# A change to a kernel

A Trainium2 kernel in raw Bass for eight cores. Each change is traced through the code before it is run; then its result is given, and at the end why.

## The inputs

From the reference program:

~~~python
D_MODEL = 1024
BATCH = 32
SEQ = 2048
DEPTH = 1
HEAD_DIM = 64
N_HEADS = D_MODEL // HEAD_DIM
NSA_HEADS = N_HEADS // 2
SB_HEADS = N_HEADS - NSA_HEADS
NSA_KV_GROUPS = 2
NSA_REP = NSA_HEADS // NSA_KV_GROUPS
CMP_BLOCK = 32
CMP_STRIDE = 16
CMP_HIDDEN = 256
SEL_BLOCK = 64
SEL_TOP = 8
SEL_QBLK = 32
WINDOW = 512
QBLK = 128
N_BUCKETS = 32
MAX_DISTANCE = 128
D_FF = 2816
CONV_WIDTH = 3
EPS = 1e-6
NEG_INF = -1e30
FORCED_BONUS = 1e6
NSA_WIDTH = NSA_HEADS * HEAD_DIM
SB_WIDTH = SB_HEADS * HEAD_DIM
KV_WIDTH = NSA_KV_GROUPS * HEAD_DIM
GATE_WIDTH = NSA_HEADS * 3
IN_SPLIT_SIZES = (NSA_WIDTH, KV_WIDTH, KV_WIDTH, KV_WIDTH, KV_WIDTH, KV_WIDTH, KV_WIDTH,
                  GATE_WIDTH, SB_WIDTH, SB_WIDTH, SB_WIDTH)
IN_COLS = sum(IN_SPLIT_SIZES)
def setup_inputs(seed: int = 0) -> dict:
    key = jax.random.key(seed)
    ks = jax.random.split(key, 24)
    f32 = jnp.float32
    L = DEPTH
    def normal(k, shape, scale):
        return jax.random.normal(k, shape, f32) * scale
    def gain(k, shape):
        return 1.0 + 0.02 * jax.random.normal(k, shape, f32)
    return {
        'x': normal(ks[0], (BATCH, SEQ, D_MODEL), 1.0),
        'norm1_w': gain(ks[1], (L, D_MODEL)),
        'w_in': normal(ks[2], (L, D_MODEL, IN_COLS), D_MODEL ** -0.5),
        'cmp_pos_k': normal(ks[3], (L, CMP_BLOCK, HEAD_DIM), 0.1),
        'cmp_pos_v': normal(ks[4], (L, CMP_BLOCK, HEAD_DIM), 0.1),
        'cmp_k_w1': normal(ks[5], (L, CMP_BLOCK * HEAD_DIM, CMP_HIDDEN), (CMP_BLOCK * HEAD_DIM) ** -0.5),
        'cmp_k_w2': normal(ks[6], (L, CMP_HIDDEN, HEAD_DIM), CMP_HIDDEN ** -0.5),
        'cmp_v_w1': normal(ks[7], (L, CMP_BLOCK * HEAD_DIM, CMP_HIDDEN), (CMP_BLOCK * HEAD_DIM) ** -0.5),
        'cmp_v_w2': normal(ks[8], (L, CMP_HIDDEN, HEAD_DIM), CMP_HIDDEN ** -0.5),
        'gate_b': normal(ks[9], (L, GATE_WIDTH), 0.01),
        'nsa_out_norm_w': gain(ks[10], (L, NSA_WIDTH)),
        'sb_out_norm_w': gain(ks[11], (L, SB_WIDTH)),
        'w_out': normal(ks[12], (L, D_MODEL, D_MODEL), D_MODEL ** -0.5),
        'norm2_w': gain(ks[13], (L, D_MODEL)),
        'w_up': normal(ks[14], (L, D_MODEL, 2 * D_FF), D_MODEL ** -0.5),
        'conv_w': normal(ks[15], (L, CONV_WIDTH, 2 * D_FF), CONV_WIDTH ** -0.5),
        'conv_b': normal(ks[16], (L, 2 * D_FF), 0.01),
        'w_down': normal(ks[17], (L, D_FF, D_MODEL), D_FF ** -0.5),
        'rel_bias': normal(ks[18], (N_BUCKETS, NSA_HEADS), 0.1),
        'final_norm_w': gain(ks[19], (D_MODEL,)),
    }
~~~

## The kernel

This version passes the check below. Parts that the changes do not touch are left out, as marked.

~~~python
import numpy as np
from contextlib import ExitStack
import concourse.bass as bass
import concourse.mybir as mybir
from concourse.bass_utils import run_bass_kernel_spmd
F32 = mybir.dt.float32
BF16 = mybir.dt.bfloat16
AF = mybir.ActivationFunctionType
ALU = mybir.AluOpType
AX = mybir.AxisListType
T = 2048
D = 1024
DFF = 2816
NCORE = 8
NEG = -30000.0
EPS = 1e-6
ENGS = ['pe', 'act', 'dve', 'pool', 'sp']
CH = 4096
NWS = 5
class Task:
    def __init__(self, eng, prio, grp, cost, r, w, ops):
        self.eng, self.prio, self.grp, self.cost, self.r, self.w, self.ops = eng, prio, grp, cost, r, w, ops
        self.nbytes = 0
def _hpush(h, x):
    h.append(x)
    i = len(h) - 1
    while i > 0:
        p = (i - 1) // 2
        if h[p] <= h[i]:
            break
        h[p], h[i] = h[i], h[p]
        i = p
# ... lines 33 to 130 left out
class Sched:
    def __init__(self):
        self.prog = {e: [] for e in ENGS}
        self.cnt = {e: 0 for e in ENGS}
        self.seen = {e: {} for e in ENGS}
        self.lastw = {}
        self.readers = {}
        self.dcnt = {}
        self.targets = {e: set() for e in ENGS}
        self.rec = None
        self.prio = 0.0
        self.grp = 0
    def _collect(self, r, w):
        deps = set()
        for k in r:
            deps.update(self.lastw.get(k, ()))
        for k in w:
            deps.update(self.lastw.get(k, ()))
            deps.update(self.readers.get(k, ()))
        return deps
# ... lines 151 to 165 left out
    def _record(self, opid, r, w):
        for k in r:
            self.readers.setdefault(k, set()).add(opid)
        for k in w:
            self.lastw[k] = {opid}
            self.readers[k] = set()
    def brk(self):
        self.grp += 1
    def fence(self, old, new):
        if self.rec is not None:
            self.rec.append(Task('fence', self.prio, self.grp, 0.0, set(), set(old) | set(new), [(tuple(old), tuple(new))]))
            return
        deps = self._collect((), list(old) + list(new))
        for k in new:
            self.lastw[k] = set(deps)
            self.readers[k] = set()
# ... lines 182 to 197 left out
    def dma(self, eng, out, in_, slot, r=(), w=(), nbytes=262144):
        if self.rec is not None:
            t = Task(eng, self.prio, self.grp, 0.55 if eng == 'pool' else 0.06, set(r), set(w), [(out, in_, slot, r, w)])
            t.nbytes = nbytes
            self.rec.append(t)
            self.brk()
            return
        waits = self._waits(eng, self._collect(r, w))
        n = self.dcnt.get(slot, 0) + 1
        self.dcnt[slot] = n
        src = ('dma', slot)
        self.prog[eng].append((waits, (lambda e, o=out, i=in_: e.dma_start(out=o, in_=i)), (src, n)))
        self._record((src, n), r, w)
    def flush(self):
# ... lines 212 to 236 left out
    def emit(self, nc, st):
        sems = {}
        def getsem(key):
            if key not in sems:
                sems[key] = st.enter_context(nc.semaphore("s%d" % len(sems)))
            return sems[key]
# ... lines 243 to 246 left out
        def wait_of(src, v):
            if isinstance(src, tuple):
                return getsem(src), 16 * v
            k = rank[src][v]
            return getsem((src, k // CH)), k % CH + 1
# ... lines 252 to 266 left out
        def run(name, e):
            for ws, fn, inc in plan[name]:
                for (s, v) in ws:
                    e.wait_ge(s, v)
                if fn is not None:
                    ins = fn(e)
                    if inc is not None:
                        ins.then_inc(inc[0], inc[1])
        block = st.enter_context(nc.Block())
        @block.tensor
        def _(e):
            run('pe', e)
        @block.scalar
        def _(e):
            run('act', e)
        @block.vector
        def _(e):
            run('dve', e)
        @block.gpsimd
        def _(e):
            run('pool', e)
        @block.sync
        def _(e):
            run('sp', e)
class Arena:
    def __init__(self, t, nelem_bf16):
        self.t = t
        self.n = nelem_bf16
        self.off = 0
        self.peak = 0
    def mark(self):
        return self.off
    def release(self, m):
        self.off = m
# ... lines 301 to 322 left out
def _t5_bucket_np(dist):
    n = np.maximum(dist, 0)
    nf = np.maximum(n, 1).astype(np.float32)
    lb = 16 + (np.log(nf / 16.0) / np.log(8.0) * 16.0).astype(np.int32)
    lb = np.minimum(lb, 31)
    return np.where(n < 16, n, lb)
def _win_chunks():
    ch = []
    for c in range(4):
        ch.append(list(range(128 * c, 128 * c + 128)))
    for g in range(2):
        ch.append(list(range(512 + 64 * g, 576 + 64 * g)) + list(range(640 + 64 * g, 704 + 64 * g)))
    ch.append(list(range(768, 896)))
    ch.append(list(range(1024, 1152)))
    for c in range(8):
        ch.append(list(range(1304 + 128 * c, 1304 + 128 * c + 128)))
    return ch
TA_COLS = list(range(896, 1024)) + list(range(1152, 1280)) + list(range(1280, 1304))
TB_COLS = list(range(2328, 2840))
# ... lines 342 to 405 left out
    cp = np.stack([cw[0], cw[1], cw[2], cb], axis=1).reshape(44, 128, 4).transpose(1, 0, 2)
# ... lines 407 to 409 left out
def build_program(nseq):
    nc = bass.Bass("TRN2", target_bir_lowering=False)
    S = Sched()
    dr = {}
    def din(name, shape):
        dr[name] = nc.dram_tensor(name, list(shape), F32, kind="ExternalInput").ap()
        return dr[name]
# ... lines 417 to 448 left out
    out_d = nc.dram_tensor("out", [nseq, T, D], F32, kind="ExternalOutput").ap()
    st = ExitStack()
    NEL = 106000
    arena_t = st.enter_context(nc.sbuf_tensor("arena", [128, NEL], BF16))
    A = Arena(arena_t, NEL)
    PSA = st.enter_context(nc.psum_tensor("ps", [128, 8, 512], F32))
    PS = [PSA[:, i, :] for i in range(8)]
    def psf(b):
        return PS[b]
    def psb(b):
        return PS[b].bitcast(BF16)
    def nel(ap):
        k = 1
        for q_ in ap.shape[1:]:
            k *= q_
        return k
    def mm(out, lhsT, rhs, start, stop, r, w, skip=False, half=False):
        c_ = max(0.07, 0.00043 * nel(out)) * (0.5 if half else 1.0)
        S.op('pe', lambda e, o=out, l=lhsT, rr=rhs, s0=start, s1=stop, sk=skip: e.matmul(o, lhsT=l, rhs=rr, start=s0, stop=s1, skip_group_check=sk), r=r, w=w, cost=c_)
    def tp(out, in_, idn, r, w):
        S.op('pe', lambda e, o=out, i=in_, d=idn: e.transpose(o, i, d), r=r, w=w, cost=0.12)
    def act(out, in_, func, r, w, bias=None, scale=None, accum=None, eng='act'):
        kw = {}
        if bias is not None:
            kw['bias'] = bias
        if scale is not None:
            kw['scale'] = scale
        if accum is not None:
            kw['accum_out'] = accum
        S.op('act', lambda e, o=out, i=in_, f=func, k=kw: e.activation(out=o, in_=i, func=f, **k), r=r, w=w, cost=0.18 + 0.00084 * nel(out) + (0.2 if accum is not None else 0.0))
    def vcost(eng, out, *ins):
        per = 0.0021 if eng == 'pool' else (0.00053 if all(q_.dtype == BF16 for q_ in (out,) + ins) else 0.00106)
        return 0.16 + per * nel(out)
    def tt(eng, out, in0, in1, op, r, w):
        S.op(eng, lambda e, o=out, a=in0, b=in1, p=op: e.tensor_tensor(out=o, in0=a, in1=b, op=p), r=r, w=w, cost=vcost(eng, out, in0, in1))
    def ts(eng, out, in0, s1, s2, op0, op1, r, w):
        if s2 is None:
            S.op(eng, lambda e, o=out, a=in0, s=s1, p=op0: e.tensor_single_scalar(out=o, in_=a, scalar=s, op=p), r=r, w=w, cost=vcost(eng, out, in0))
        else:
            S.op(eng, lambda e, o=out, a=in0, x1=s1, x2=s2, p0=op0, p1=op1: e.tensor_scalar(out=o, in0=a, scalar1=x1, scalar2=x2, op0=p0, op1=p1), r=r, w=w, cost=vcost(eng, out, in0))
    def stt(eng, out, in0, scalar, in1, op0, op1, r, w):
        S.op(eng, lambda e, o=out, a=in0, s=scalar, b=in1, p0=op0, p1=op1: e.scalar_tensor_tensor(out=o, in0=a, scalar=s, in1=b, op0=p0, op1=p1), r=r, w=w, cost=vcost(eng, out, in0))
    def cp(eng, out, in_, r, w):
        if eng == 'act':
            S.op('act', lambda e, o=out, i=in_: e.copy(out=o, in_=i), r=r, w=w, cost=0.18 + 0.00084 * nel(out))
        else:
            S.op(eng, lambda e, o=out, i=in_: e.tensor_copy(out=o, in_=i), r=r, w=w, cost=vcost(eng, out, in_))
    def rsq(vec, scale, key):
        act(vec, vec, AF.Ln, [key], [key], bias=EPS, scale=scale)
        act(vec, vec, AF.Exp, [key], [key], scale=-0.5)
    def run_pipeline(items, lags):
        n = len(items)
        L = max(lags)
        for s_ in range(n + L):
            for j_, lag in enumerate(lags):
                k = s_ - lag
                if 0 <= k < n:
                    items[k][j_]()
    def run_sched(items):
        ev = {}
        for k, stages in enumerate(items):
            for (lag, prio, fn) in stages:
                ev.setdefault(k + lag, []).append((prio, k, len(ev), fn))
        for s_ in sorted(ev):
            for e_ in sorted(ev[s_], key=lambda q: q[:2]):
                e_[3]()
    def memset(eng, ap, val, w):
        S.op(eng, lambda e, a=ap, v=val: e.memset(a, v), r=(), w=w, cost=0.1 + 0.0005 * nel(ap))
    def recip(v, key):
        S.op('dve', lambda e, v=v: e.reciprocal(out=v, in_=v), r=[key], w=[key], cost=0.17 + 0.0011 * nel(v))
    def reduce_add(out, in_, r, w):
        S.op('dve', lambda e, o=out, i=in_: e.tensor_reduce(out=o, in_=i, axis=AX.X, op=ALU.add), r=r, w=w, cost=0.16 + 0.00106 * nel(in_))
    ident = A.alloc([128], BF16)
# ... lines 522 to 527 left out
    strict = A.alloc([128], BF16)
    wincorr = A.alloc([128], BF16)
    band = A.alloc([224], BF16)
    patc = A.alloc([8, 512], BF16)
    addc = A.alloc([16, 32], F32)
    corr = A.alloc([8, 256], BF16)
    vcA = A.alloc([2, 97], BF16)
    b31c = A.alloc([8], F32)
# ... lines 536 to 538 left out
    onormw = A.alloc([512], F32)
    w2k = A.alloc([2, 128], BF16)
    w2v = A.alloc([2, 64], BF16)
    cbrow = A.alloc([256], F32)
# ... lines 543 to 545 left out
    S.rec = []
    S.prio = 1.0
    def ld(eng, dst, src, slot, wkey):
        S.dma(eng, dst, src, slot=slot, r=ld_after, w=wkey if isinstance(wkey, list) else [wkey], nbytes=512 * nel(dst))
    ld_after = []
    vck = [('vc', Q) for Q in range(4)]
    S.prio = -2.0
    ld('pool', ident, cid_d, 'c0', 'ident')
    ld('sp', normw1, n1_d[0:1, :].partition_broadcast(128), 'c10', 'normw1')
    S.prio = 1.0
# ... lines 556 to 558 left out
    def init_late():
        ld_after.append(('ub0', 1))
        S.prio = 1.0
        init_consts()
        S.prio = 0.0
    m0 = A.mark()
    corg = A.alloc([8, 256], F32)
    patg = A.alloc([8, 512], F32)
    cmk = A.alloc([256], F32)
    pmk = A.alloc([512], F32)
    posT = A.alloc([32], BF16)
    posB = A.alloc([32, 64], BF16)
    m0e = A.mark()
    A.release(m0)
    def init_consts():
        ld('sp', b31c, b31_d[0:1, :].partition_broadcast(128), 'c17', 'b31c')
        ld('pool', wincorr, cwc_d, 'c3', 'wincorr')
        ld('pool', band[0:42], cbd_d, 'c4', 'band')
        ld('sp', addc.rearrange("p a b -> p (a b)"), cadd_d, 'c5', 'addc')
        ld('pool', vcA[:, 0, 65:97], covl_d, 'c6', vck)
        ld('pool', vcA[:, 1, 65:97], covl_d, 'c7', vck)
        ld('sp', onormw, on_d[0:1, 0:512].partition_broadcast(128), 'c13', 'onormw')
        ld('pool', w2k.rearrange("p a b -> p (a b)"), w2k_d.rearrange("p a b -> p (a b)"), 'c14', 'w2k')
        ld('pool', w2v.rearrange("p a b -> p (a b)"), w2v_d.rearrange("p a b -> p (a b)"), 'c15', 'w2v')
        ld('pool', posT, posT_d, 'c16', 'posT')
        ld('sp', corg.rearrange("p a b -> p (a b)"), cor_d.rearrange("p a b -> p (a b)"), 'c18', 'corg')
        ld('sp', cmk, ccm_d, 'c23', 'cmk')
        ld('sp', patg[0:42].rearrange("p a b -> p (a b)"), pat_d.rearrange("p a b -> p (a b)"), 'c19', 'patg')
        ld('sp', pmk[0:42], cpm_d, 'c24', 'pmk')
        for h in range(8):
            stt('dve', corr[:, h, :], corg[:, h, :], b31c[:, h:h + 1], cmk, ALU.subtract, ALU.add, ['corg', 'b31c', 'cmk'], ['corr'])
        for h in range(8):
            stt('dve', patc[0:42, h, :], patg[0:42, h, :], b31c[0:42, h:h + 1], pmk[0:42], ALU.subtract, ALU.add, ['patg', 'b31c', 'pmk'], ['patc'])
        cp('dve', posB, posT.unsqueeze(2).to_broadcast([128, 32, 64]), ['posT'], ['posB'])
        S.prio = 2.0
        ld('pool', tri, ctri_d, 'c1', 'tri')
        ld('pool', trix, ctrx_d, 'c20', 'trix')
        ld('pool', strict, cstr_d, 'c2', 'strict')
        ld('sp', identf, cid_d, 'c21', 'identf')
        for e in range(2):
            for f in range(2):
                memset('dve', ones2[64 * e:64 * e + 64, f:f + 1], 1.0 if e == f else 0.0, ['ones2'])
        ld('sp', onormT, onT_d, 'c22', 'onormT')
        ld('sp', convp.rearrange("p a b -> p (a b)"), cp_d.rearrange("p a b -> p (a b)"), 'c9', 'convp')
    S.prio = -1.0
# ... lines 604 to 609 left out
    def w_load(src):
        k = wstate['issued']
        S.dma('pool', ws[k % NWS], src, slot='ws%d' % (k % NWS), w=[('ws', k % NWS)], nbytes=262144)
        wstate['issued'] = k + 1
    def w_issue():
        k = wstate['mlp']
        if k < len(mlp_plan):
            wstate['mlp'] = k + 1
            w_load(mlp_plan[k])
    def w_get():
        k = wstate['next']
        wstate['next'] = k + 1
        assert k < wstate['issued']
        return ws[k % NWS].rearrange("p (a b) -> p a b", a=8), ('ws', k % NWS)
    lo64, hi64 = slice(0, 64), slice(64, 128)
    groups = {}
    def buf(group, shape, dtype, keys):
        o0 = A.off
        ap = A.alloc(shape, dtype)
        groups.setdefault(group, []).append((o0, A.off, list(keys)))
        return ap
    live = [(m0, m0e, ['corg', 'patg', 'cmk', 'pmk', 'posT', 'posB'])]
    def claim(group):
        for (o0, o1, keys) in groups[group]:
# ... lines 634 to 650 left out
    qa = buf('att1', [8, 512], BF16, ['qa', ('qm', 0), ('qm', 1)])
    ksA = buf('att1', [2, 2048], BF16, ['ksM'] + [('ks', Q) for Q in R4])
    kwA = buf('att1', [2, 2, 512], BF16, [('kw', 0), ('kw', 1)])
    kcvcT = buf('att1', [16, 33, 2], BF16, ['kcvc', 'kch'])
    kcmpT = buf('att1', [2, 128], BF16, [('kc', Q) for Q in R4])
# ... lines 656 to 660 left out
    PT = [buf('n', [2, 512], BF16, [('PT', k)]) for k in range(4)]
# ... lines 662 to 685 left out
    geluT = buf('c', [2, 128], BF16, ['geluT'])
# ... lines 687 to 736 left out
    def utb(Q):
        return uTs[1 if Q == 1 else 0]
    def utk(Q):
        return ('uT', 1 if Q == 1 else 0)
    def mixk(Q):
        return [('mix', Q)] + ([('uT', 1)] if Q == 3 else [])
    def fbank(ring):
        pos['f'] += 1
        return ring[pos['f'] % len(ring)]
    def evac(eng, dst, src, scale, rk, wk):
        if eng == 'act':
            act(dst, src, AF.Copy, rk, wk, scale=scale)
        else:
            ts('dve', dst, src, scale, None, ALU.mult, None, rk, wk)
    def chain(bk, n, l_fn, r_fn, rk):
        for dc in range(8):
            if dc == 4:
                S.brk()
                S.prio += 1.0
            mm(psf(bk)[:, 0:n], l_fn(dc), r_fn(dc), dc == 0, dc == 7, rk, [('ps', bk)])
        S.brk()
    def proj_F(Q, ch, ring, engs, parts):
        def go():
            w_load(win_d[ch].rearrange("p a b -> p (a b)"))
            wch, wk = w_get()
            bk = fbank(ring)
            chain(bk, 512, lambda dc: wch[:, dc, :], lambda dc: utb(Q)[:, dc, :], [wk, utk(Q)])
            eng = engs[pos['f'] % len(engs)]
            for (dst, src, scale, keyw) in parts:
                evac(eng, dst, src(psf(bk)), scale, [('ps', bk)], [keyw])
        return go
    def norm1_units(b, Q, ring):
        units = []
        for il in range(4):
            def mk(il=il):
                i = 4 * Q + il
                xb, kx = xb4[il % 2], ('xb4', il % 2)
                ub, ku = ub3[il % 2], ('ub', il % 2)
                if Q < 3:
                    xb, kx = xb0[il % 3], ('xb0', il % 3)
                    ub, ku = ub0[il % 2], ('ub0', il % 2)
                kr = ('rstd', i)
                rc = rstd[:, i:i + 1]
                def go():
                    S.dma('sp', xb, x_d[b, 128 * i:128 * i + 128, :], slot='y%d' % (il % 3 if Q < 3 else 4 + il % 2), w=[kx], nbytes=524288)
                    if Q < 3:
                        act(ub, xb, AF.Square, [kx], [ku, kr], accum=rc)
                    else:
                        tt('dve', xsq, xb, xb, ALU.mult, [kx], ['xsq'])
                        reduce_add(rc, xsq, ['xsq'], [kr])
                    rsq(rc, 1.0 / D, kr)
                    stt('dve', ub, xb, rc, normw1, ALU.mult, ALU.mult, [kx, kr, 'normw1'], [ku])
                    bk = fbank(ring)
                    S.brk()
                    for dc in range(8):
                        tp(psb(bk)[:, dc * 128:(dc + 1) * 128], ub[:, dc * 128:(dc + 1) * 128], ident, [ku, 'ident'], [('ps', bk)])
                    S.brk()
                    cp('dve', utb(Q)[:, :, 128 * il:128 * il + 128], psb(bk).rearrange("p (a b) -> p a b", a=8), [('ps', bk)], [utk(Q)])
                return go
            units.append(mk())
        return units
    def projn_units(Q, ring, engs):
        units = []
        for c in range(4):
            units.append(proj_F(Q, c, ring, engs, [(qa[0:64, 2 * c + e, :], (lambda p, e=e: p[64 * e:64 * e + 64, :]), 0.125, 'qa') for e in range(2)]))
        for g in range(2):
            units.append(proj_F(Q, 4 + g, ring, engs, [(kcvcT[:, :, 1:33, g].rearrange("p j n -> p n j"), (lambda p: p.rearrange("p (n j) -> p n j", j=16)), 1.0, 'kcvc')]))
        units.append(proj_F(Q, 6, ring, engs, [(ksA[0:64, g, 512 * Q:512 * Q + 512], (lambda p, g=g: p[64 * g:64 * g + 64, :]), 1.0, ('ks', Q)) for g in range(2)]))
        units.append(proj_F(Q, 7, ring, engs, [(kwA[0:64, g, Q % 2, :], (lambda p, g=g: p[64 * g:64 * g + 64, :]), 1.0, ('kw', Q % 2)) for g in range(2)]))
        for il in range(4):
            def mk(il=il):
                i = 4 * Q + il
                def go():
                    bk = fbank(ring)
                    chain(bk, 280, lambda dc: utb(Q)[:, dc, 128 * il:128 * il + 128], lambda dc: wta[:, dc, :], ['wta', utk(Q)])
                    cp('dve', vAll[:, i, :, :, 0:64], psf(bk)[:, 0:256].rearrange("p (v g d) -> p v g d", v=2, g=2), [('ps', bk)], [('va', Q)])
                    tt('dve', gT[:, i, :], psf(bk)[:, 256:280], gateb, ALU.add, [('ps', bk), 'gateb'], [('gT', Q)])
                    if il == 3:
                        gv = gT[:, 4 * Q:4 * Q + 4, :]
                        act(gv, gv, AF.Exp, [('gT', Q)], [('gT', Q)], scale=-1.0)
                        ts('dve', gv, gv, 1.0, None, ALU.add, None, [('gT', Q)], [('gT', Q)])
                        recip(gv, ('gT', Q))
                return go
            units.append(mk())
        return units
    def comp_units(Q, ring):
        w1_, w1k = (w1s0, 'w1s0') if Q == 0 else (w1sb, 'w1sb')
        def c0():
            S.dma('pool', w1_.rearrange("p a b -> p (a b)"), w1_d.rearrange("p a b -> p (a b)"), slot=w1k, w=[w1k], nbytes=2097152)
        def c1():
            bk = fbank(ring)
            for i in range(32):
# ... lines 829 to 831 left out
                for kv in range(2):
                    rows = slice(64 * kv, 64 * kv + 64)
                    mm(psf(bk)[rows, 0:256], kcvcT[rows, i % 16, i // 16:i // 16 + 32, :].rearrange("p n g -> p (n g)"), w1_[rows, i, :], i == 0, i == 31, [w1k, 'kcvc', 'kch'], [('ps', bk)], skip=True, half=True)
            S.brk()
            if Q < 3:
                cp('dve', kcvcT[:, :, 0, :], kcvcT[:, :, 32, :], ['kcvc'], ['kch'])
            tt('dve', gx, psf(bk)[:, 0:256], cbrow, ALU.add, [('ps', bk), 'cbrow'], ['gx'])
            tt('dve', gt_, gx, gx, ALU.mult, ['gx'], ['gt'])
# ... lines 840 to 842 left out
            ts('dve', gt_, gt_, 1.0, None, ALU.add, None, ['gt'], ['gt'])
            recip(gt_, 'gt')
            tt('dve', gel, gx, gt_, ALU.mult, ['gx', 'gt'], ['gel'])
        def c2():
            bk = fbank(ring)
            for hcc in range(2):
                tp(psb(bk)[:, 128 * hcc:128 * hcc + 128], gel[:, 128 * hcc:128 * hcc + 128], ident, ['gel', 'ident'], [('ps', bk)])
            S.brk()
            cp('dve', geluT.rearrange("p a b -> p (a b)"), psb(bk)[:, 0:256], [('ps', bk)], ['geluT'])
        def c3():
            bk = fbank(ring)
            for hcc in range(2):
                mm(psf(bk)[0:64, 0:64], w2k[:, hcc, 0:64], geluT[:, hcc, 0:64], hcc == 0, hcc == 1, ['w2k', 'geluT'], [('ps', bk)], skip=True)
            S.brk()
            cp('dve', kcmpT[0:64, :, 32 * Q:32 * Q + 32], psf(bk)[0:64, 0:64].rearrange("p (n g) -> p g n", g=2), [('ps', bk)], [('kc', Q)])
            if Q == 0:
                memset('dve', kcmpT[0:64, :, 0:1], 0.0, [('kc', 0)])
        def c4():
            bk = fbank(ring)
            for g in range(2):
                for hcc in range(2):
                    mm(psf(bk)[0:32, 64 * g:64 * g + 64], geluT[:, hcc, 64 + g:128:2], w2v[:, hcc, :], hcc == 0 and g == 0, hcc == 1, ['w2v', 'geluT'], [('ps', bk)], skip=True)
            S.brk()
            cp('dve', vcA[32 * Q:32 * Q + 32, :, 0:64], psf(bk)[0:32, 0:128].rearrange("p (g d) -> p g d", g=2), [('ps', bk)], [('vc', Q)])
            if Q == 0:
                memset('dve', vcA[0:1, :, 0:64], 0.0, [('vc', 0)])
        return [c0, c1, c2, c3, c4]
    def projs_units(Q, ring, engs):
        def w0():
            S.dma('pool', wtb.rearrange("p a b -> p (a b)"), wtb_d.rearrange("p a b -> p (a b)"), slot='wtb', w=['wtb'], nbytes=1048576)
        units = [w0]
        for il in range(4):
            def mk(il=il):
                i = 4 * Q + il
                def go():
                    bk = fbank(ring)
                    chain(bk, 512, lambda dc: utb(Q)[:, dc, 128 * il:128 * il + 128], lambda dc: wtb[:, dc, :], ['wtb', utk(Q)])
                    cp(engs[pos['f'] % len(engs)], vS[:, i, :], psf(bk), [('ps', bk)], [('vs', Q)])
                return go
            units.append(mk())
        return units
    def projqk_units(Q, hps, ring, engs):
        units = []
        for c in hps:
            units.append(proj_F(Q, 8 + c, ring, engs, [(qsT[:, c, :], (lambda p: p), 0.125, ('qs', c))]))
            units.append(proj_F(Q, 12 + c, ring, engs, [(ksbT[:, c, 512 * Q:512 * Q + 512], (lambda p: p), 1.0, ('kb', Q, c))]))
        return units
    st_ = {'f': 0}
    def zslot():
        pos['z'] += 1
        return 2 * (pos['z'] % 2)
    OB = 4
    okeys = [('ps', 4), ('ps', 5)]
    def finalize(g, rp, branch, Q):
        on, kon = onsa2[g], ('onsa', g)
# ... lines 898 to 900 left out
        OO = PSA[:, OB:OB + 2, :].rearrange("p e (a c) -> p e a c", a=4)
        h0 = 4 * g + 2 * rp
        ts('dve', rd, OO[:, :, :, 64], 1e-30, None, ALU.max, None, okeys, [('rd', f)])
        recip(rd, ('rd', f))
        gv = gT.rearrange("p a (h b) -> p b h a", b=3)[:, branch, h0:h0 + 2, 4 * Q:4 * Q + 4]
        tt('dve', sc, rd, gv, ALU.mult, [('rd', f), ('gT', Q)], [('sc', f)])
        ov = on.rearrange("p (a r) d -> p r a d", a=4)[:, 2 * rp:2 * rp + 2, :, :]
        scb = sc.unsqueeze(3).to_broadcast([128, 2, 4, 64])
        if branch == 0:
            tt('dve', impS[g][:, 2 * rp:2 * rp + 2, :, :], OO[:, :, :, 65:97], rd.unsqueeze(3).to_broadcast([128, 2, 4, 32]), ALU.mult, okeys + [('rd', f)], [('imp', g)])
        if branch == 2:
            tt('dve', ov, OO[:, :, :, 0:64], scb, ALU.mult, okeys + [('sc', f)], [kon])
        else:
            tt('dve', tm, OO[:, :, :, 0:64], scb, ALU.mult, okeys + [('sc', f)], [('tm', f)])
            tt('dve', ov, ov, tm, ALU.add, [('tm', f), kon], [kon])
    def topk(g, Q, ring):
# ... lines 917 to 919 left out
        for tl in range(4):
            S.op('dve', lambda e, tl=tl, sc_=sc_: e.max(out=top8[:, tl, :], in_=sc_[:, tl, :]), r=[ksc], w=['top8'], cost=0.2)
        ts('dve', thr, top8[:, :, 7], -5e29, None, ALU.max, None, ['top8'], ['thr'])
        tt('dve', negm[g], sc_, thr.unsqueeze(2).to_broadcast([128, 4, 32]), ALU.is_lt, [ksc, 'thr'], [('negm', g)])
        bk = fbank(ring)
        S.brk()
        for tl in range(4):
            tp(psb(bk)[0:32, tl * 128:tl * 128 + 128], negm[g][:, tl, :], ident, [('negm', g), 'ident'], [('ps', bk)])
        S.brk()
        cp('dve', qa[64:96, 4 * g:4 * g + 4, :], psb(bk)[0:32, 0:512].unsqueeze(1).to_broadcast([32, 4, 512]), [('ps', bk)], [('qm', g)])
    def headnorm(g, Q, ring):
        on, kon = onsa2[g], ('onsa', g)
# ... lines 932 to 935 left out
        tt('dve', nmb[g], sqt.rearrange("p (a r) d -> p a (r d)", a=4),
           onormw[:, 256 * g:256 * g + 256].unsqueeze(1).to_broadcast([128, 4, 256]), ALU.mult, ['sqt', 'onormw'], [('nm', g)])
        bk = fbank(ring)
        S.brk()
        for cc in range(2):
            for tl in range(4):
                tp(psb(bk)[:, 512 * cc + 128 * tl:512 * cc + 128 * tl + 128], nmb[g][:, tl, 128 * cc:128 * cc + 128], ident, [('nm', g), 'ident'], [('ps', bk)])
        S.brk()
        cp('act', mixT[:, 2 * g:2 * g + 2, 512 * Q:512 * Q + 512], psb(bk).rearrange("p (a b) -> p a b", a=2), [('ps', bk)], mixk(Q))
    def at(p0, lag):
        S.brk()
        S.prio = p0 + lag
    def cmp_item(Q, g, rp, k_, ring):
        def go(p0):
            zb = zslot()
            zk = [('ps', zb), ('ps', zb + 1)]
            pt, pk = PT[k_ % 4], ('PT', k_ % 4)
            nv = 32 * Q + 32
            hh = [4 * g + 2 * rp, 4 * g + 2 * rp + 1]
            kck = [('kc', q_) for q_ in range(Q + 1)]
            at(p0, 0)
            for e in range(2):
                mm(psf(zb + e)[0:nv, :], kcmpT[0:64, g, 0:nv], qa[0:64, hh[e], :], True, False, kck + ['qa'], [zk[e]])
            for e in range(2):
                mm(psf(zb + e)[0:nv, :], band[0:42, 96 - 32 * Q:96 - 32 * Q + nv], patc[0:42, hh[e], :], False, True, ['band', 'patc'], [zk[e]])
            act(pt[0:nv], PSA[0:nv, zb:zb + 2, :], AF.Exp, zk, [pk])
            at(p0, 2)
            for e in range(2):
                O = psf(OB + e).rearrange("p (a c) -> p a c", a=4)
                for tl in range(4):
                    mm(O[:, tl, 0:97], pt[0:nv, e, 128 * tl:128 * tl + 128], vcA[0:nv, g, :], tl == 0, tl == 3, [pk] + [('vc', q_) for q_ in range(Q + 1)], [okeys[e]], skip=True)
            at(p0, 2)
            finalize(g, rp, 0, Q)
            if rp == 1:
                at(p0, 4)
                topk(g, Q, ring)
        return go
    def att_item(Q, g, rp, branch, segs, first, last, k_, ring):
        def go(p0):
            zb = zslot()
            zk = [('ps', zb), ('ps', zb + 1)]
            pt, pk = PT[k_ % 4], ('PT', k_ % 4)
            hh = [4 * g + 2 * rp, 4 * g + 2 * rp + 1]
            lo = 128 * min(sg[1] for sg in segs)
            hi = 128 * (max(sg[2] for sg in segs) + 1)
            at(p0, 0)
            for e in range(2):
                ops = []
                for (c, t0, t1) in segs:
                    if branch == 1:
                        kT, kk = ksA[0:96, g, 128 * c:128 * c + 128], [('ks', c // 4), 'ksM']
                    else:
                        kT, kk = kwA[0:96, g, c // 4 % 2, 128 * (c % 4):128 * (c % 4) + 128], [('kw', c // 4 % 2)]
                    ops.append((kT, qa[0:96, hh[e], 128 * t0:128 * t1 + 128], 128 * t0, 128 * t1 + 128, kk + ['qa', ('qm', g)]))
                for (c, t0, t1) in segs:
                    a0, a1 = max(t0, c - 4 * Q), min(t1, c + 1 - 4 * Q)
                    if a0 <= a1:
                        o0 = a0 + 4 * Q - c
                        ops.append((ident, corr[:, hh[e], 128 * o0:128 * o0 + 128 * (a1 - a0 + 1)], 128 * a0, 128 * a1 + 128, ['ident', 'corr']))
                    if branch == 2 and t0 <= c + 4 - 4 * Q <= t1:
                        tw = c + 4 - 4 * Q
                        ops.append((ident, wincorr, 128 * tw, 128 * tw + 128, ['ident', 'wincorr']))
                for n_, (l_, r_, c0, c1, kk) in enumerate(ops):
                    mm(psf(zb + e)[:, c0:c1], l_, r_, n_ == 0, n_ == len(ops) - 1, kk, [zk[e]], skip=True)
            act(pt[:, :, lo:hi], PSA[:, zb:zb + 2, lo:hi], AF.Exp, zk, [pk])
            at(p0, 2)
            st0 = first
            for e in range(2):
                O = psf(OB + e).rearrange("p (a c) -> p a c", a=4)
                st1 = st0
                for (c, t0, t1) in segs:
                    for tl in range(t0, t1 + 1):
                        mm(O[:, tl, 0:65], pt[:, e, 128 * tl:128 * tl + 128], vAll[:, c, 0 if branch == 1 else 1, g, :], st1, False, [pk, ('va', c // 4)], [okeys[e]], skip=True)
                        st1 = False
            if last:
                at(p0, 2)
                finalize(g, rp, branch, Q)
                if branch == 1 and rp == 1:
                    at(p0, 6)
                    headnorm(g, Q, ring)
        return go
    def win_segs(Q):
        if Q == 0:
            return [[(0, 0, 3)], [(1, 1, 3)], [(2, 2, 3)], [(3, 3, 3)]]
        return [[(4 * Q - 4, 0, 0), (4 * Q + 1, 1, 3)], [(4 * Q - 3, 0, 1), (4 * Q + 2, 2, 3)], [(4 * Q - 2, 0, 2), (4 * Q + 3, 3, 3)],
                [(4 * Q - 1, 0, 3)], [(4 * Q, 0, 3)]]
    def nsa_items(Q, ring):
        items = []
        for branch, gs in ((2, (0,)), (0, (0,)), (2, (1,)), (0, (1,)), (1, (0, 1))):
            for g in gs:
                for rp in range(2):
                    if branch == 0:
                        items.append(cmp_item(Q, g, rp, len(items), ring))
                        continue
                    sl = win_segs(Q) if branch == 2 else [[(c, max(0, c - 4 * Q), 3)] for c in range(4 * Q + 4)]
                    for n_, segs in enumerate(sl):
                        items.append(att_item(Q, g, rp, branch, segs, n_ == 0, n_ == len(sl) - 1, len(items), ring))
        return items
    def sb_item(Q, hp, c, k_, ring):
        def go(p0):
            lo = 128 * (max(c, 4 * Q) - 4 * Q)
            zb = 0
            E, SP, X = Eb[k_ % 3], SPb[k_ % 3], Xb[k_ % 3]
            kE, kS, kX = ('E', k_ % 3), ('SP', k_ % 3), ('X', k_ % 3)
            diag = c >= 4 * Q
            first = (c == 4 * Q + 3)
            zk = [('ps', zb), ('ps', zb + 1)]
            ck = [('ps', 4), ('ps', 5)]
            hs = [lo64, hi64]
            at(p0, 0)
            for e in range(2):
                mm(psf(zb + e)[:, lo:512], ksbT[hs[e], hp, 128 * c:128 * c + 128], qsT[hs[e], hp, lo:512], True, not diag, [('kb', c // 4, hp), ('qs', hp)], [zk[e]], half=True)
            if diag:
                for e in range(2):
                    mm(psf(zb + e)[:, lo:lo + 128], ident, strict, False, True, ['ident', 'strict'], [zk[e]])
            act(E[:, :, lo:512], PSA[:, zb:zb + 2, lo:512], AF.Exp, zk, [kE])
            act(SP[:, :, lo:512], E[:, :, lo:512], AF.Ln, [kE], [kS], bias=1.0)
            at(p0, 1)
            for e in range(2):
                mm(psf(4 + e)[:, lo:512], tri, SP[:, e, lo:512], first, c == 0, ['tri', kS], [ck[e]], skip=True)
            act(X[:, :, lo:512], PSA[:, 4:6, lo:512], AF.Exp, ck, [kX], scale=-1.0)
            tt('dve', X[:, :, lo:512], E[:, :, lo:512], X[:, :, lo:512], ALU.mult, [kE, kX], [kX])
            at(p0, 1.5)
            if c > 0:
                for e in range(2):
                    mm(psf(4 + e)[:, lo:512], trix, SP[:, e, lo:512], False, False, ['trix', kS], [ck[e]], skip=True)
            at(p0, 2)
            for e in range(2):
                mm(psf(6)[hs[e], lo:512], vS[:, c, 128 * hp + 64 * e:128 * hp + 64 * e + 64], X[:, e, lo:512], first, c == 0, [kX, ('vs', c // 4)], [('ps', 6)], skip=True, half=True)
            if c == 0:
                ob, ko = osb[hp % 2], ('osb', hp % 2)
                cp('dve', ob, psf(6), [('ps', 6)], [ko])
                tt('dve', rsd, ob, ob, ALU.mult, [ko], ['rsd'])
                at(p0, 4)
                nb = fbank(ring)
                for tl in range(4):
                    mm(psf(nb)[:, 2 * tl:2 * tl + 2], rsd[:, 128 * tl:128 * tl + 128], ones2, tl == 0, tl == 3, ['ones2', 'rsd'], [('ps', nb)], skip=True)
                at(p0, 4)
                act(rsm, psf(nb)[:, 0:8], AF.Ln, [('ps', nb)], ['rsm'], bias=EPS, scale=1.0 / 64)
                act(rsm, rsm, AF.Exp, ['rsm'], ['rsm'], scale=-0.5)
                S.brk()
                for tl in range(4):
                    for e in range(2):
                        mm(psf(nb)[hs[e], 128 * tl:128 * tl + 128], rsm[:, 2 * tl + e:2 * tl + e + 1].to_broadcast([128, 64]), identf, tl == 0, tl == 3, ['rsm', 'identf'], [('ps', nb)], skip=True, half=True)
                S.brk()
                stt('dve', mixT[:, 4 + hp, 512 * Q:512 * Q + 512], ob, onormT[:, 4 + hp:5 + hp], psf(nb), ALU.mult, ALU.mult, [ko, 'onormT', ('ps', nb)], mixk(Q))
        return go
    def sb_items(Q, ring):
        items = []
        for hp in range(4):
            for c in range(4 * Q + 3, -1, -1):
                items.append(sb_item(Q, hp, c, len(items), ring))
        return items
# ... lines 1089 to 1091 left out
        for (units, f0, f1) in fills:
# ... lines 1093 to 1107 left out
    def out_units(b, i, ring, busy):
# ... lines 1109 to 1111 left out
        rc, kr = rstd[:, i:i + 1], ('rstd', i)
        def u_h(half):
            def go():
                if half == 0:
                    S.dma('sp', xb, x_d[b, 128 * i:128 * i + 128, :], slot='hx%d' % (i % 2), w=[kx], nbytes=524288)
                bk = fbank(ring)
                for c in range(8):
                    if c == 4:
                        S.brk()
                        S.prio += 1.0
                    mm(psf(bk), mixT[:, c, 128 * i:128 * i + 128], wout[:, c, 512 * half:512 * half + 512], c == 0, c == 7, [('mix', i // 4), 'wout'], [('ps', bk)])
                S.brk()
                sl = slice(512 * half, 512 * half + 512)
                tt('dve', h_[:, sl], psf(bk), xb[:, sl], ALU.add, [('ps', bk), kx], [kh])
            return go
        def u_n():
            S.dma('sp', out_d[b, 128 * i:128 * i + 128, :], h_, slot='hst%d' % (i % 3), r=[kh], w=[('outh', i)], nbytes=524288)
            if busy:
                tt('pool', xb, h_, h_, ALU.mult, [kh], [kx])
                reduce_add(rc, xb, [kx], [kr])
            else:
                act(ub, h_, AF.Square, [kh], [ku, kr], accum=rc)
            rsq(rc, 1.0 / D, kr)
            stt('dve', ub, h_, rc, normw2, ALU.mult, ALU.mult, [kh, kr, 'normw2'], [ku])
        def u_t():
            bk = fbank(ring)
            S.brk()
            for dc in range(8):
                tp(psb(bk)[:, dc * 128:(dc + 1) * 128], ub[:, dc * 128:(dc + 1) * 128], ident, [ku, 'ident'], [('ps', bk)])
            S.brk()
            cp('dve' if busy or i % 2 else 'act', u2T[:, :, 128 * i:128 * i + 128], psb(bk).rearrange("p (a b) -> p a b", a=8), [('ps', bk)], [('u2', i)])
        return [u_h(0), u_h(1), u_n, u_t]
    def out_seq(b, tiles, ring, busy):
        us = [out_units(b, i, ring, busy) for i in tiles]
        seq = []
        for k in range(len(us) + 1):
            if k < len(us):
                seq += us[k][:3]
            if k > 0:
                seq.append(us[k - 1][3])
        return seq
    def actT(j):
        return actL[:, j, :] if j < 16 else actH[:, j - 16, :]
    def up_items(b, blk):
        items = []
        for j in range(22):
            def go(p0, j=j):
                n_ = j % 2
                for which, accs, fc in ((0, accg, j), (1, accv_, 22 + j)):
                    wch, wk = w_get()
                    pb = 4 * n_ + 2 * which
                    gk = [('ps', pb), ('ps', pb + 1)]
                    for half in range(2):
                        at(p0, 0)
                        c0 = 1024 * blk + 512 * half
                        for dc in range(8):
                            mm(psf(pb + half), wch[:, dc, :], u2T[:, dc, c0:c0 + 512], dc == 0, dc == 7, [wk] + [('u2', i) for i in range(c0 // 128, c0 // 128 + 4)], [gk[half]])
                    G = PSA[:, pb:pb + 2, :].rearrange("p a b -> p (a b)")
                    ac, ak = accs[n_], ('acc', which, n_)
                    act(ac, G, AF.Identity, gk + ['convp'], [ak], bias=convp[:, fc, 3:4], scale=convp[:, fc, 2:3])
                    stt('dve', ac[:, 1:1024], G[:, 0:1023], convp[:, fc, 1:2], ac[:, 1:1024], ALU.mult, ALU.add, gk + ['convp', ak], [ak])
                    stt('dve', ac[:, 2:1024], G[:, 0:1022], convp[:, fc, 0:1], ac[:, 2:1024], ALU.mult, ALU.add, gk + ['convp', ak], [ak])
                    if blk == 0:
                        cp('dve', halo[:, fc, :], G[:, 1022:1024], gk + [ak], [('halo', fc)])
                    else:
                        stt('dve', ac[:, 0:2], halo[:, fc, :], convp[:, fc, 0:1], ac[:, 0:2], ALU.mult, ALU.add, [('halo', fc), 'convp', ak], [ak])
                        stt('dve', ac[:, 0:1], halo[:, fc, 1:2], convp[:, fc, 1:2], ac[:, 0:1], ALU.mult, ALU.add, [('halo', fc), 'convp', ak], [ak])
                    w_issue()
                act(accg[n_], accg[n_], AF.Silu, [('acc', 0, n_)], [('acc', 0, n_)])
                tt('pool', actT(j), accg[n_], accv_[n_], ALU.mult, [('acc', 0, n_), ('acc', 1, n_)], [('act', j)])
                if blk == 0:
                    S.dma('pool', wdn[:, j, :], wdn_d[j], slot='wdn%d' % (j % 4), r=[('act', max(0, j - 2))], w=[('wdn', j)], nbytes=262144)
            items.append(go)
        return items
    def down_items(b, blk):
        items = []
        for tl in range(8):
            i = 8 * blk + tl
            for half in range(2):
                def go(p0, tl=tl, i=i, half=half):
                    xb, kx = dxb[i % 2], ('dx', i % 2)
                    ob, ko = dob[i % 2], ('do', i % 2)
                    kf = ('fx', i)
                    if half == 0:
                        S.dma('sp', xb, out_d[b, 128 * i:128 * i + 128, :], slot='dx%d' % (i % 2), r=[('outh', i)], w=[kx], nbytes=524288)
                    pb = 4 + (2 * tl + half) % 4
                    at(p0, 0)
                    for j in range(22):
                        if j in (8, 16, 20):
                            S.brk()
                        mm(psf(pb), actT(j)[:, 128 * tl:128 * tl + 128], wdn[:, j, 512 * half:512 * half + 512], j == 0, j == 21, [('act', j), ('wdn', j)], [('ps', pb)])
                    S.brk()
                    sl = slice(512 * half, 512 * half + 512)
                    tt('dve', xb[:, sl], psf(pb), xb[:, sl], ALU.add, [('ps', pb), kx], [kx])
                    if half == 1:
                        act(ob, xb, AF.Square, [kx], [ko, kf], accum=fx[:, i:i + 1])
                        rsq(fx[:, i:i + 1], 1.0 / D, kf)
                        stt('dve', ob, xb, fx[:, i:i + 1], normwf, ALU.mult, ALU.mult, [kx, kf, 'normwf'], [ko])
                        S.dma('sp', out_d[b, 128 * i:128 * i + 128, :], ob, slot='ost%d' % (i % 2), r=[ko], w=[('outf', i), ('outh', i)], nbytes=524288)
                items.append(go)
        return items
    def prelude(b, ring):
        def p0():
            claim('att1')
            claim('x0')
            S.dma('pool', wta.rearrange("p a b -> p (a b)"), wta_d.rearrange("p a b -> p (a b)"), slot='wta', w=['wta'], nbytes=573440)
            for g in range(2):
                S.dma('pool', ksA[64:96, g, :], cblk_d, slot='blk%d' % g, w=['ksM'])
            memset('dve', kwA[64:96].rearrange("p a b c -> p (a b c)").bitcast(F32), 0.0, [('kw', 0), ('kw', 1)])
            memset('dve', qa[64:96].rearrange("p a b -> p (a b)").bitcast(F32), 0.0, [('qm', 0), ('qm', 1)])
            memset('dve', vAll[:, :, :, :, 64:65], 1.0, [('va', Q) for Q in range(4)])
            memset('dve', kcvcT[:, :, 0:1, :], 0.0, ['kch'])
        def p1():
            claim('w10')
            comp_units(0, ring)[0]()
        def p2():
            bk = fbank(ring)
            for i in range(32):
                for kv in range(2):
                    rows = slice(64 * kv, 64 * kv + 64)
                    mm(psf(bk)[rows, 0:256], posB[rows, i, :], w1s0[rows, i, :], i == 0, i == 31, ['w1s0', 'posB'], [('ps', bk)], skip=True, half=True)
            S.brk()
            cp('dve', cbrow, psf(bk)[:, 0:256], [('ps', bk)], ['cbrow'])
        return [p0] + norm1_units(b, 0, ring) + ([init_late] if b == 0 else []) + [p1] + projn_units(0, ring, ['act', 'dve']) + ([p2] if b == 0 else [])
    RP = [0, 1, 2, 3]
# ... lines 1237 to 1240 left out
    for b in range(nseq):
        S.prio = pos['p'] + 0.5
# ... lines 1243 to 1249 left out
        for Q in range(4):
            claim('n')
            claim('wtb')
            RN, RS = [6, 7], [2, 3, 7]
# ... lines 1254 to 1264 left out
            claim('s')
            units = projqk_units(Q, range(nh, 4), RS, ['dve'])
            if Q < 3:
                cu = comp_units(Q + 1, RS)
                def c_1(cu=cu):
                    claim('c')
                    cu[1]()
                units += [cu[0]] + ([] if early else norm1_units(b, Q + 1, RS)) + projn_units(Q + 1, RS, ['act', 'dve'] if Q == 0 else ['dve']) + [c_1] + cu[2:]
            else:
                def o_0():
                    claim('u2')
                    claim('out')
                    S.dma('pool', wout, wout_d.rearrange("c p n -> p c n"), slot='wout', w=['wout'], nbytes=2097152)
                    S.dma('sp', normw2, n2_d[0:1, :].partition_broadcast(128), slot='nw2', w=['normw2'], nbytes=524288)
# ... lines 1279 to 1302 left out
_CACHE = {}
def kernel(**inputs):
    x = np.ascontiguousarray(np.asarray(inputs['x'], dtype=np.float32))
    B = x.shape[0]
# ... lines 1307 to 1320 left out
~~~

## The check

Each version is built for the chip and then run in the instruction-level simulator with its race detector on. The run must end, and the outputs must be finite and agree with the reference within bounds. A version can fail by a data race, a semaphore race, a deadlock, NaN or inf, wrong values, a read of memory that it has not written, or a refusal by the build. The simulator fills memory that was never written with NaN and refuses most reads of bytes that still belong to an earlier tile. The race detector takes semaphore waits and drains, with what follows from them, as order. Queue order serves between TensorE's matmuls and transposes, except in the row-tile case below; on another engine it does not order a compute instruction's write after an earlier compute instruction's read, whatever the distance. It also counts as data races, when nothing orders them, two engines on one PSUM bank and 32-partition quadrant, reads included; two matmuls from different row tiles of one tiling mode into one bank and quadrant; and two Pool instructions in which different Q7 cores both read or both write the same 16 partitions, the cores being counted from each operand's start partition. A wait on an engine's compute instruction covers its earlier compute instructions. Most reads of SBUF or PSUM bytes last written under another tensor's name are refused, padding included.

## Change 1, to the kernel above

~~~diff
--- before.py
+++ after.py
@@ -573,6 +573,9 @@
     def init_consts():
         ld('sp', b31c, b31_d[0:1, :].partition_broadcast(128), 'c17', 'b31c')
         ld('pool', wincorr, cwc_d, 'c3', 'wincorr')
+        memset('dve', band.bitcast(F32), 0.0, ['band'])
+        memset('dve', patc[0:64].rearrange("p a b -> p (a b)").bitcast(F32), 0.0, ['patc'])
+        memset('dve', patc[64:128, 4:8, :].rearrange("p a b -> p (a b)").bitcast(F32), 0.0, ['q2'])
         ld('pool', band[0:42], cbd_d, 'c4', 'band')
         ld('sp', addc.rearrange("p a b -> p (a b)"), cadd_d, 'c5', 'addc')
         ld('pool', vcA[:, 0, 65:97], covl_d, 'c6', vck)
@@ -798,11 +801,11 @@
     def projn_units(Q, ring, engs):
         units = []
         for c in range(4):
-            units.append(proj_F(Q, c, ring, engs, [(qa[0:64, 2 * c + e, :], (lambda p, e=e: p[64 * e:64 * e + 64, :]), 0.125, 'qa') for e in range(2)]))
+            units.append(proj_F(Q, c, ring, engs, [(qa[0:64, 2 * c + e, :], (lambda p, e=e: p[64 * e:64 * e + 64, :]), 0.125, 'qa') for e in range(2)] + [(patc[64:128, c, :], (lambda p: p[64:128, :]), 0.125, 'q2')]))
         for g in range(2):
             units.append(proj_F(Q, 4 + g, ring, engs, [(kcvcT[:, :, 1:33, g].rearrange("p j n -> p n j"), (lambda p: p.rearrange("p (n j) -> p n j", j=16)), 1.0, 'kcvc')]))
         units.append(proj_F(Q, 6, ring, engs, [(ksA[0:64, g, 512 * Q:512 * Q + 512], (lambda p, g=g: p[64 * g:64 * g + 64, :]), 1.0, ('ks', Q)) for g in range(2)]))
-        units.append(proj_F(Q, 7, ring, engs, [(kwA[0:64, g, Q % 2, :], (lambda p, g=g: p[64 * g:64 * g + 64, :]), 1.0, ('kw', Q % 2)) for g in range(2)]))
+        units.append(proj_F(Q, 7, ring, engs, [(kwA[64 * e:64 * e + 64, g, Q % 2, :], (lambda p, g=g: p[64 * g:64 * g + 64, :]), 1.0, ('kw', Q % 2)) for e in range(2) for g in range(2)]))
         for il in range(4):
             def mk(il=il):
                 i = 4 * Q + il
@@ -852,11 +855,11 @@
         def c3():
             bk = fbank(ring)
             for hcc in range(2):
-                mm(psf(bk)[0:64, 0:64], w2k[:, hcc, 0:64], geluT[:, hcc, 0:64], hcc == 0, hcc == 1, ['w2k', 'geluT'], [('ps', bk)], skip=True)
+                mm(psf(bk)[:, 0:64], w2k[:, hcc, :], geluT[:, hcc, 0:64], hcc == 0, hcc == 1, ['w2k', 'geluT'], [('ps', bk)], skip=True)
             S.brk()
-            cp('dve', kcmpT[0:64, :, 32 * Q:32 * Q + 32], psf(bk)[0:64, 0:64].rearrange("p (n g) -> p g n", g=2), [('ps', bk)], [('kc', Q)])
+            cp('dve', kcmpT[:, :, 32 * Q:32 * Q + 32], psf(bk)[:, 0:64].rearrange("p (n g) -> p g n", g=2), [('ps', bk)], [('kc', Q)])
             if Q == 0:
-                memset('dve', kcmpT[0:64, :, 0:1], 0.0, [('kc', 0)])
+                memset('dve', kcmpT[:, :, 0:1], 0.0, [('kc', 0)])
         def c4():
             bk = fbank(ring)
             for g in range(2):
@@ -945,6 +948,9 @@
     def at(p0, lag):
         S.brk()
         S.prio = p0 + lag
+    qk = ['qa', 'q2']
+    def qe(e, h, c0, c1):
+        return qa[0:64, h, c0:c1] if e == 0 else patc[64:128, h // 2, c0:c1]
     def cmp_item(Q, g, rp, k_, ring):
         def go(p0):
             zb = zslot()
@@ -955,9 +961,9 @@
             kck = [('kc', q_) for q_ in range(Q + 1)]
             at(p0, 0)
             for e in range(2):
-                mm(psf(zb + e)[0:nv, :], kcmpT[0:64, g, 0:nv], qa[0:64, hh[e], :], True, False, kck + ['qa'], [zk[e]])
+                mm(psf(zb + e)[0:nv, :], kcmpT[64 * e:64 * e + 64, g, 0:nv], qe(e, hh[0], 0, 512), True, False, kck + [qk[e]], [zk[e]], half=True)
             for e in range(2):
-                mm(psf(zb + e)[0:nv, :], band[0:42, 96 - 32 * Q:96 - 32 * Q + nv], patc[0:42, hh[e], :], False, True, ['band', 'patc'], [zk[e]])
+                mm(psf(zb + e)[0:nv, :], band[:, 96 - 32 * Q:96 - 32 * Q + nv], patc[:, hh[e], :], False, True, ['band', 'patc', 'q2'], [zk[e]])
             act(pt[0:nv], PSA[0:nv, zb:zb + 2, :], AF.Exp, zk, [pk])
             at(p0, 2)
             for e in range(2):
@@ -979,24 +985,25 @@
             lo = 128 * min(sg[1] for sg in segs)
             hi = 128 * (max(sg[2] for sg in segs) + 1)
             at(p0, 0)
+            ops = []
+            for (c, t0, t1) in segs:
+                for e in range(2):
+                    if branch == 1:
+                        ops.append((e, ksA[0:96, g, 128 * c:128 * c + 128], qa[0:96, hh[e], 128 * t0:128 * t1 + 128], 128 * t0, 128 * t1 + 128, [('ks', c // 4), 'ksM', 'qa', ('qm', g)], False))
+                    else:
+                        ops.append((e, kwA[64 * e:64 * e + 64, g, c // 4 % 2, 128 * (c % 4):128 * (c % 4) + 128], qe(e, hh[0], 128 * t0, 128 * t1 + 128), 128 * t0, 128 * t1 + 128, [('kw', c // 4 % 2), qk[e]], True))
             for e in range(2):
-                ops = []
-                for (c, t0, t1) in segs:
-                    if branch == 1:
-                        kT, kk = ksA[0:96, g, 128 * c:128 * c + 128], [('ks', c // 4), 'ksM']
-                    else:
-                        kT, kk = kwA[0:96, g, c // 4 % 2, 128 * (c % 4):128 * (c % 4) + 128], [('kw', c // 4 % 2)]
-                    ops.append((kT, qa[0:96, hh[e], 128 * t0:128 * t1 + 128], 128 * t0, 128 * t1 + 128, kk + ['qa', ('qm', g)]))
                 for (c, t0, t1) in segs:
                     a0, a1 = max(t0, c - 4 * Q), min(t1, c + 1 - 4 * Q)
                     if a0 <= a1:
                         o0 = a0 + 4 * Q - c
-                        ops.append((ident, corr[:, hh[e], 128 * o0:128 * o0 + 128 * (a1 - a0 + 1)], 128 * a0, 128 * a1 + 128, ['ident', 'corr']))
+                        ops.append((e, ident, corr[:, hh[e], 128 * o0:128 * o0 + 128 * (a1 - a0 + 1)], 128 * a0, 128 * a1 + 128, ['ident', 'corr'], False))
                     if branch == 2 and t0 <= c + 4 - 4 * Q <= t1:
                         tw = c + 4 - 4 * Q
-                        ops.append((ident, wincorr, 128 * tw, 128 * tw + 128, ['ident', 'wincorr']))
-                for n_, (l_, r_, c0, c1, kk) in enumerate(ops):
-                    mm(psf(zb + e)[:, c0:c1], l_, r_, n_ == 0, n_ == len(ops) - 1, kk, [zk[e]], skip=True)
+                        ops.append((e, ident, wincorr, 128 * tw, 128 * tw + 128, ['ident', 'wincorr'], False))
+            of = [[n_ for n_, o_ in enumerate(ops) if o_[0] == e] for e in range(2)]
+            for n_, (e, l_, r_, c0, c1, kk, hf) in enumerate(ops):
+                mm(psf(zb + e)[:, c0:c1], l_, r_, n_ == of[e][0], n_ == of[e][-1], kk, [zk[e]], skip=True, half=hf)
             act(pt[:, :, lo:hi], PSA[:, zb:zb + 2, lo:hi], AF.Exp, zk, [pk])
             at(p0, 2)
             st0 = first
@@ -1217,7 +1224,6 @@
             S.dma('pool', wta.rearrange("p a b -> p (a b)"), wta_d.rearrange("p a b -> p (a b)"), slot='wta', w=['wta'], nbytes=573440)
             for g in range(2):
                 S.dma('pool', ksA[64:96, g, :], cblk_d, slot='blk%d' % g, w=['ksM'])
-            memset('dve', kwA[64:96].rearrange("p a b c -> p (a b c)").bitcast(F32), 0.0, [('kw', 0), ('kw', 1)])
             memset('dve', qa[64:96].rearrange("p a b -> p (a b)").bitcast(F32), 0.0, [('qm', 0), ('qm', 1)])
             memset('dve', vAll[:, :, :, :, 64:65], 1.0, [('va', Q) for Q in range(4)])
             memset('dve', kcvcT[:, :, 0:1, :], 0.0, ['kch'])
~~~

### Trace

1. The hunks, in order.
- `init_consts`: three DVE memsets: all of `band` (key 'band'), `patc[0:64]` (key 'patc'), `patc[64:128, 4:8, :]` (new key 'q2').
- `projn_units`, c in 0..3: a third evacuation, PSUM rows 64:128 into `patc[64:128, c, :]`, key 'q2'.
- `projn_units`, chunk 7: `kwA` written on both partition halves, key ('kw', Q % 2).
- `c3`: matmul takes `w2k[:, hcc, :]`, output 128 partitions; copy and memset cover all of `kcmpT`.
- New `qk`, `qe`.
- `cmp_item`: q·k matmuls on K=64 rows at partition 0 or 64; the `band`/`patc` matmul grows from K=42 to K=128.
- `att_item`: one `ops` list; branch 2 uses K=64 rows at partition 0 or 64; banks `zb + e`.
- `prelude`: the memset of `kwA[64:96]` is removed.

2. Memset legality. `band` is 224 bf16, 112 fp32 words per partition. `patc` has 8×512 bf16, and slice 4:8 starts 4096 bytes in and is contiguous. Alignment of the starts is decided in `alloc`, which is left out. Partition starts are 0 and 64.

3. Order of the memsets against other writers. `_collect` adds `lastw` for every written key, so `ld(band[0:42])` follows the 'band' memset and the `stt` into `patc[0:42, h, :]` follows the 'patc' memset. `prelude` returns `[p0] + norm1 + [init_late] + [p1] + projn_units(0, ...)`, so the 'q2' memset is recorded before the first 'q2' evacuation; its columns (h 4:8) are also disjoint from c 0:4. How `list_schedule` reorders tasks is left out.

4. Is every byte of the K=128 read written? `band[:, ...]`: rows 0:42 loaded, rows 42:128 zero. Columns: Q=0 gives 96:128, Q=1 64:128, Q=3 0:128, inside 224. `patc[:, h, :]`: rows 0:42 from `stt`, rows 42:64 from the memset, rows 64:128 from the memset for h 4..7 and from the evacuations for h 0..3. Those rows hold finite queries and multiply zero rows of `band`, adding 0. The read list `['band', 'patc', 'q2']` names all writers, so coverage is complete.

5. Head mapping of `qe`. Chunk c holds head 2c on PSUM rows 0:64 and head 2c+1 on rows 64:128, as `qa[0:64, 2 * c + e, :]` shows. `hh[0] = 4g + 2rp`. For e=0, `qa[0:64, hh[0]]` is the old operand. For e=1, `hh[0] // 2 = 2g + rp`: (g0,rp0) gives c=0, head 1; (g0,rp1) c=1, head 3; (g1,rp1) c=3, head 7. Each equals `hh[1]`, with the same 0.125 scale.

6. Can the next Q's 'q2' evacuation overtake readers? All e=1 readers and the band matmuls list 'q2', and `_collect` adds `readers` for a write. `projn_units(Q + 1)` is recorded after `claim('s')`. `patc` is allocated before `m0` and belongs to no claimed group, so the key alone carries the order.

7. `kwA`. Both halves receive `p[64 * g:64 * g + 64]`; the lambda binds g, and the destination is evaluated inside the comprehension. Source and destination partitions differ for (e0,g1) and (e1,g0): one PSUM input, SBUF output, so the two-SBUF-input quadrant rule is not touched. All four parts use one `eng`. Rows 96:128 exist because `buf` shapes give only the free dims of the 128-partition arena. Reads at slot `c // 4 % 2`: Q=0 reads slot 0, Q=1 slots 0 and 1, Q=3 chunks 8..15, slots 0 and 1, each written whole by chunk 7.

8. The removed memset. It zeroed the key rows that met `qa[64:96]` in branch 2; branch 2 now contracts over 64 rows and omits those rows, so the sum is unchanged. It was also the first writer of the 'kw' keys after `claim('att1')`. `fence` sets `lastw` for the new keys, and the first evacuation inherits those waits through `_collect`.

9. Row tiles in `att_item`, branch 2. The Trainium skill, "PSUM — Partial Sum Buffer", states that different row tiles must not write one bank together. Q=0, seg (0,0,3): e0 rows 0:64 into `zb`, e1 rows 64:128 into `zb+1`, then K=128 `ident` matmuls. Q=1, segs (0,0,0),(5,1,3): e0→zb, e1→zb+1, e0→zb, e1→zb+1. A bank always sees the same row tile: `zslot` gives 0 or 2, so banks 0 and 2 take tile 0 and banks 1 and 3 take tile 64. The K=128 matmuls are another tiling mode with one row tile, and queue order serves there. Reuse of a slot waits for the `act` that read `zk`.

10. Start flags. For Q=1 item one, `of[0] = [0, 2, ...]` and `of[1] = [1, 3, ...]`. Op 0 clears bank zb and writes columns 0:128; op 1 clears only zb+1; op 2 writes 128:512 on clear bits and overwrites. Seg (0,0,0): a0=0, a1=-3, no `corr`; tw=0 adds `wincorr` on 0:128. Seg (5,1,3): a0=1, a1=2, `corr` on 128:384, accumulating. Per bank the sequence equals the old one, with all outputs on 128 partitions. Branch 1 is only interleaved by e.

11. `cmp_item` tiles. K=64 at rows 0 or 64, M = nv = 32, 64, 96, 128, output from partition 0, banks as in step 9. Operands for e=1 both start at partition 64. The band matmul into `zb+1` formerly had K=42 at row 0; with K=128 it no longer shares the 64-row mode with the row-64 tile, which removes the cross-tile pair. It writes the same `[0:nv]` partitions and accumulates.

12. `c3` and `kcmpT[64:128]`. Output row m is `w2k[:, hcc, m]` against `geluT`. For e=1 the keys are right only if columns 64:128 of `w2k` repeat columns 0:64. Is that so? `cmp_k_w2` is 256×64, two chunks of 128×64, as `w2v = A.alloc([2, 64])` holds for V. Yet `w2k = A.alloc([2, 128])`, and the load fills the whole flattened tile, so the upper 64 columns are written and ordered by 'w2k'. Their content comes from `_prep_weights`, which is left out. The printed lines show no wrong value, only a width of twice 64 with no other reader. Columns `32 * Q:32 * Q + 32` reach 96:128 at Q=3, within 128; the Q=0 memset zeroes both halves under ('kc', 0).

13. Semaphores and space. No DMA or slot is added, and no allocation changes. DVE and ACT get extra instructions whose waits come from keys; two evacuations of one bank stay on one engine.

14. Weighing. No printed line gives a certain fault. The riskiest new access is the e=1 matmul into bank `zb + 1` from the row-64 tile followed by the band matmul; it is closed by `band[:, ...]` and `patc[:, hh[e], :]` at K=128 with the memsets behind them. The open point is the content of `w2k[:, :, 64:128]`, which would give wrong values if it were not a copy. A lesser one is alignment for the fp32 bitcasts. The forecast is a pass.

Verdict before the run: it passes the check (chance of passing: 77 in 100).

### Result

The version passed the check. It also gave the right result on a Trainium2 chip.

## Why change 1 passed

A near version failed with a data race:

~~~text
PsumBankConflict: PSUM bank conflict (core 0): PE WRITE(ps) and the earlier PE WRITE(ps) both use PSUM bank 3, partitions 0-31, and nothing orders them: the earlier instruction is PE instruction #356 and engine PE is only synchronized with PE instructions through #328. PSUM collision: two Tensor Engine matmuls from different row tiles (stationary operands at SBUF partitions 64 and 0, tiling mode 64x32) write the same PSUM bank quadrant (partitions 0-31 and 0-31) without ordering. The PE array runs different row tiles of one tiling mode concurrently; on trn2 this is NRT error 1004 (PSUM_COLLISION) at 4 or more fp32 columns per matmul and silently wrong sums at 1-2 columns.
[cut]
~~~

From that version to this one:

~~~diff
--- before.py
+++ after.py
@@ -574,4 +574,7 @@
         ld('sp', b31c, b31_d[0:1, :].partition_broadcast(128), 'c17', 'b31c')
         ld('pool', wincorr, cwc_d, 'c3', 'wincorr')
+        memset('dve', band.bitcast(F32), 0.0, ['band'])
+        memset('dve', patc[0:64].rearrange("p a b -> p (a b)").bitcast(F32), 0.0, ['patc'])
+        memset('dve', patc[64:128, 4:8, :].rearrange("p a b -> p (a b)").bitcast(F32), 0.0, ['q2'])
         ld('pool', band[0:42], cbd_d, 'c4', 'band')
         ld('sp', addc.rearrange("p a b -> p (a b)"), cadd_d, 'c5', 'addc')
@@ -961,5 +964,5 @@
                 mm(psf(zb + e)[0:nv, :], kcmpT[64 * e:64 * e + 64, g, 0:nv], qe(e, hh[0], 0, 512), True, False, kck + [qk[e]], [zk[e]], half=True)
             for e in range(2):
-                mm(psf(zb + e)[0:nv, :], band[0:42, 96 - 32 * Q:96 - 32 * Q + nv], patc[0:42, hh[e], :], False, True, ['band', 'patc'], [zk[e]])
+                mm(psf(zb + e)[0:nv, :], band[:, 96 - 32 * Q:96 - 32 * Q + nv], patc[:, hh[e], :], False, True, ['band', 'patc', 'q2'], [zk[e]])
             act(pt[0:nv], PSA[0:nv, zb:zb + 2, :], AF.Exp, zk, [pk])
             at(p0, 2)
~~~

The exposed place is bank `zb + 1` in `cmp_item`. For e=1 the q·k matmul takes `kcmpT[64 * e:64 * e + 64, g, 0:nv]` as its stationary operand, at partition 64, and the band matmul writes the same `psf(zb + e)[0:nv, :]` two instructions later, with only TensorE queue order between them.

The Trainium skill, "PSUM — Partial Sum Buffer", states that different row tiles must not write one bank together; the message counts such a pair within one tiling mode and agrees with that page.

In the near version the second matmul kept `band[0:42, ...]`, 42 rows from partition 0. The message names stationary operands at partitions 64 and 0, mode 64x32, bank 3, partitions 0-31. That fits `zb = 2`, e=1, Q=0, `nv = 32`; #356 is likely the e=1 q·k matmul. In the original kernel both stationary operands started at partition 0, so they shared one row tile and queue order served.

`band[:, 96 - 32 * Q:96 - 32 * Q + nv]` with `patc[:, hh[e], :]` makes the matmul 128 rows deep, outside the 64-row mode. The three memsets make the wider read sound: `band` rows 42:128 are zero, `patc` rows 42:64 and `patc[64:128, 4:8, :]` are written, and 'q2' in the read list orders the query rows that meet those zeros.

The trace in hindsight. Step 11 decided it: at K=128 the band matmul leaves the 64-row mode, the very pair the near version's message reports. Step 4 closed the wider read.

Steps 2 (`alloc`), 3 (`list_schedule`) and 12 (`_prep_weights`) rested on left-out lines, and step 7's 128 partitions for `kwA` were inferred from the arena's shape, with `alloc` unseen. The build's acceptance settles the alignment of the fp32 bitcasts. Correct values in the check and on the chip settle that `w2k[:, :, 64:128]` yields the right keys for e=1.

To carry over. When a change moves one matmul of a PSUM accumulation to a stationary operand at partition 64, check every other matmul into that bank and quadrant for one of the same tiling mode at another row tile. If one is widened to 128 rows, check that every added row of both operands is written and that one side is zero.
